# A change to a kernel

A Trainium2 kernel in raw Bass. Each change is traced through the code before it is run; then its result is given, and at the end why.

## The inputs

From the reference program:

~~~python
D_MODEL = 1024
BATCH = 1
SEQ = 256
DEPTH = 2
CHUNK = 64
HEAD_DIM = 64
N_Q_HEADS = D_MODEL // HEAD_DIM
GQA_GROUP = 8
N_KV_HEADS = N_Q_HEADS // GQA_GROUP
WINDOW = 128
WIN_CHUNKS = WINDOW // CHUNK
ROPE_THETA = 10000.0
CONV_CHANNELS = D_MODEL
CONV_WIDTH = 31
D_FF = 2816
FFN_CONV_WIDTH = 3
EPS = 1e-5
NEG_INF = -1e30
ATTN_W = N_Q_HEADS * HEAD_DIM
KV_W = N_KV_HEADS * HEAD_DIM
IN_PROJ = ATTN_W + 2 * KV_W + 2 * CONV_CHANNELS + 2 * D_MODEL
SPLITS = (ATTN_W, ATTN_W + KV_W, ATTN_W + 2 * KV_W, ATTN_W + 2 * KV_W + 2 * CONV_CHANNELS)
kernel_name = 'hybrid_swa_sink_conformer_conv_convffn'
_drawn_inputs = setup_inputs
def setup_inputs(seed: int = 0) -> dict:
    key = jax.random.key(seed)
    ks = jax.random.split(key, 20)
    f32 = jnp.float32
    def nrm(k, shape, scale):
        return jax.random.normal(k, shape, f32) * scale
    x = jax.random.normal(ks[0], (BATCH, SEQ, D_MODEL), f32)
    stream_offset = jax.random.randint(ks[1], (BATCH,), 0, 64, dtype=jnp.int32) * CHUNK
    positions = stream_offset[:, None] + jnp.arange(SEQ, dtype=jnp.int32)[None, :]
    return {
        'x': x,
        'positions': positions,
        'attn_norm_g': 1.0 + nrm(ks[2], (DEPTH, D_MODEL), 0.02),
        'w_in': nrm(ks[3], (DEPTH, D_MODEL, IN_PROJ), D_MODEL ** -0.5),
        'attn_sinks': nrm(ks[4], (DEPTH, N_Q_HEADS), 0.5),
        'w_attn_o': nrm(ks[5], (DEPTH, ATTN_W, D_MODEL), ATTN_W ** -0.5),
        'conv_dw_w': nrm(ks[6], (DEPTH, CONV_WIDTH, CONV_CHANNELS), CONV_WIDTH ** -0.5),
        'conv_dw_b': nrm(ks[7], (DEPTH, CONV_CHANNELS), 0.02),
        'conv_ln_g': 1.0 + nrm(ks[8], (DEPTH, CONV_CHANNELS), 0.02),
        'conv_ln_b': nrm(ks[9], (DEPTH, CONV_CHANNELS), 0.02),
        'w_conv_o': nrm(ks[10], (DEPTH, CONV_CHANNELS, D_MODEL), CONV_CHANNELS ** -0.5),
        'w_out': nrm(ks[11], (DEPTH, D_MODEL, D_MODEL), D_MODEL ** -0.5),
        'ffn_norm_g': 1.0 + nrm(ks[12], (DEPTH, D_MODEL), 0.02),
        'w_ffn_up': nrm(ks[13], (DEPTH, D_MODEL, 2 * D_FF), D_MODEL ** -0.5),
        'ffn_dw_w': nrm(ks[14], (DEPTH, FFN_CONV_WIDTH, 2 * D_FF), FFN_CONV_WIDTH ** -0.5),
        'ffn_dw_b': nrm(ks[15], (DEPTH, 2 * D_FF), 0.02),
        'w_ffn_down': nrm(ks[16], (DEPTH, D_FF, D_MODEL), D_FF ** -0.5),
        'final_norm_g': 1.0 + nrm(ks[17], (D_MODEL,), 0.02),
    }
def setup_inputs(seed=0):
    import zlib
    import numpy as np
    out = dict(_drawn_inputs(seed))
    spreads = {}
    factors = {'attn_norm_g': 4.548,
     'attn_sinks': 8.0,
     'conv_dw_b': 2.673,
     'conv_ln_g': 4.945,
     'conv_ln_b': 5.633,
     'ffn_norm_g': 2.891,
     'ffn_dw_b': 2.8,
     'final_norm_g': 2.871}
    for name, (base, spread) in spreads.items():
        noise = np.random.default_rng([zlib.crc32(name.encode()), seed]).standard_normal(out[name].shape)
        drawn = base * np.exp(spread * noise) if base else spread * noise
        out[name] = __import__('jax').numpy.asarray(drawn.astype(out[name].dtype))
    for name, factor in factors.items():
        out[name] = (out[name] * factor).astype(out[name].dtype)
    return out
~~~

## The kernel

This version passes the check below. Parts that the changes do not touch are left out, as marked.

~~~python
import concourse.bass as bass
from concourse import mybir
from contextlib import ExitStack
DEPTH, D_MODEL, SEQ = 2, 1024, 256
CHUNK, HEAD_DIM, N_HEADS, N_KV = 64, 64, 16, 2
CONV_WIDTH, D_FF = 31, 2816
THETA, EPS = 10000.0, 1e-5
P = 128
NT = D_MODEL // P
T = SEQ
FT = D_FF // P
N_CHUNKS = SEQ // CHUNK
N_PAIRS = N_HEADS // 2
GROUPS = N_CHUNKS * N_KV
GROUP_PAIRS = N_PAIRS // N_KV
BLOCKS = 16
UNIT = BLOCKS * P
RING = 3
U_GLU, U_KV, U_Q, U_GATE = 0, 8, 9, 13
U_AO, U_CO, U_OUT, U_FFN = 21, 25, 29, 33
FFN_STEPS = FT // 2
UNITS = U_FFN + 3 * FFN_STEPS
AHEAD = 2
PIECES = 4
# ... lines 25 to 30 stand in the diff
PA_SINK = PA_CW + NT * CONV_WIDTH
PA_FW = PA_SINK + N_PAIRS
NPAR = PA_FW + 2 * FT * 4
C_FREQ, C_EPS, C_HALFPI, C_GAIN, C_SWAP, C_ID = 0, 1, 2, 4, 20, 148
NCONST, NEARLY = 276, 20
TAPS = CONV_WIDTH
CONV_STEPS = TAPS * NT // 2
ROUNDING = 1.5 * 2.0 ** 23
PI_BELOW = 3.1415925
ANGLE_SCALES = (2 ** 20, 2 ** 10, 1)
TABLE_STEPS = 4 + 5 * len(ANGLE_SCALES)
def pi_parts(scale):
    import numpy as np
    rest, parts = np.float64(2 * np.pi * scale), []
    for _ in range(2):
        unit = 2.0 ** (np.floor(np.log2(rest)) - 11)
        parts.append(float(np.floor(rest / unit) * unit))
        rest = rest - parts[-1]
    return parts + [float(np.float32(rest))]
def hybrid_encoder(nc, x_in, pos_in, const_in, par_in, gf_in, w_in, y_out):
# ... lines 51 to 53 left out
    with ctx:
        def sb(name, shape, dt=f32):
            return ctx.enter_context(nc.sbuf_tensor(name, shape, dt))
        def pb(name):
            return ctx.enter_context(nc.psum_tensor(name, [P, 2, T], f32))
        def sem(name):
            return ctx.enter_context(nc.semaphore(name))
        raw = [sb(f"raw{s}", [P, UNIT]) for s in range(RING)]
        whi = [sb(f"whi{s}", [P, UNIT], f32r) for s in range(RING)]
        wlo = [sb(f"wlo{s}", [P, UNIT], f32r) for s in range(RING)]
        x = sb("x", [P, NT, T])
        hh, hl = sb("hh", [P, NT, T], f32r), sb("hl", [P, NT, T], f32r)
        oh, ol = sb("oh", [P, NT, T], f32r), sb("ol", [P, NT, T], f32r)
        uh, ul = sb("uh", [P, NT, T], f32r), sb("ul", [P, NT, T], f32r)
# ... lines 68 to 73 stand in the diff
        upad = sb("upad", [P, NT, CONV_WIDTH - 1 + T])
        cv = sb("cv", [P, NT, T])
        gate = sb("gate", [P, 2, NT, T])
        qk = sb("qk", [P, 4096])
        qr = qk[0:HEAD_DIM, :].rearrange("p (i c o t) -> p i c o t", i=N_PAIRS, c=N_CHUNKS, o=2)
        sq = qk[:, 0:2048].rearrange("p (n t) -> p n t", n=NT)
        h32 = qk[:, 2048:4096].rearrange("p (n t) -> p n t", n=NT)
        fbuf = qk[:, 2048:4096].rearrange("p (a n t) -> p a n t", a=2, n=4)
        kvraw = sb("kvraw", [P, 2, T])
        kr = sb("kr", [HEAD_DIM, N_KV, T])
        vwin = sb("vwin", [P, N_CHUNKS, P])
        probs = [sb(f"probs{i}", [P, GROUP_PAIRS, P]) for i in range(2)]
        probsT = [sb(f"probsT{i}", [P, GROUP_PAIRS, P]) for i in range(2)]
        top = sb("top", [P, GROUPS, GROUP_PAIRS, 2])
        less_top = sb("less_top", [P, GROUPS, GROUP_PAIRS, 2])
        mass = sb("mass", [P, GROUPS, GROUP_PAIRS, 2])
        whole, share = sb("whole", [P, GROUPS, GROUP_PAIRS]), sb("share", [P, GROUPS, GROUP_PAIRS])
        lnv, rstd = sb("lnv", [P, T]), sb("rstd", [P, T])
# ... lines 92 to 95 left out
        ang, aabs = sb("ang", [P, 2, P])[:, :, :], sb("aabs", [P, 2, P])[:, :, :]
        pu = [pb(f"pu{s}") for s in range(RING)]
        ps = [pb(f"ps{i}") for i in range(2)]
        pt, po, pc = pb("pt"), pb("po"), pb("pc")
        down = [ps[0], ps[1], pt, pc]
        swish = [pt, pc]
        outputs = po[:, 0, :].rearrange("p (b t) -> p b t", b=GROUP_PAIRS)
        raw_in = [sem(f"raw_in{s}") for s in range(RING)]
        piece_in = [[sem(f"piece_in{s}_{p}") for p in range(PIECES)] for s in range(RING)]
        hi_ready = [sem(f"hi_ready{s}") for s in range(RING)]
        lo_ready = [sem(f"lo_ready{s}") for s in range(RING)]
        unit_done = [sem(f"unit_done{s}") for s in range(RING)]
        x_in_s = [sem(f"x_in{p}") for p in range(NT // 2)]
        c_in, matrices_in, pos_s, gf_in_s = sem("const_in"), sem("matrices_in"), sem("pos_in"), sem("gf_in")
        par_in_s = [sem(f"par_in{l}") for l in range(DEPTH)]
# ... lines 111 to 116 stand in the diff
        kv_raw, q_raw, rot_done, rope_ab, rope_done = sem("kv_raw"), sem("q_raw"), sem("rot_done"), sem("rope_ab"), sem("rope_done")
        vt_done, v_ready = sem("vt_done"), sem("v_ready")
        s_done, mx_step, exp_done, den_step, p_ready = sem("s_done"), sem("mx_step"), sem("exp_done"), sem("den_step"), sem("p_ready")
        tr_done, pt_ready, pv_done, oh_ready, ol_ready = sem("tr_done"), sem("pt_ready"), sem("pv_done"), sem("oh_ready"), sem("ol_ready")
        xc_ready, t_ready, silu_ready, uh_ready, ul_ready = sem("xc_ready"), sem("t_ready"), sem("silu_ready"), sem("uh_ready"), sem("ul_ready")
        gate_ready, m_step = sem("gate_ready"), sem("m_step")
        down_zero, down_done, up_ready, f_conv0, f_tap, f_silu, f_ready, fh_ready, fl_ready = [
            sem(n) for n in ("down_zero", "down_done", "up_ready", "f_conv0", "f_tap", "f_silu", "f_ready", "fh_ready", "fl_ready")]
# ... lines 125 to 130 stand in the diff
            return n + PIECES
        def lo_count(s, n):
            return n + POOL_PIECES[s]
        def result_read(l, u):
            if u < U_KV:
                return u_ready, l * NT + u + 1
            if u < U_GATE:
                return rope_ab, l * 10 + 2 * (u - U_KV) + 1
            if u < U_AO:
                return gate_ready, l * NT + u - U_GATE + 1
            if u < U_CO:
                return m_step, l * 12 + u - U_AO + 1
# ... lines 143 to 147 left out
        def _(sp):
            def load_unit(s, at):
                sp.dma_start(raw[s][:, :], w_in[at, :, :].rearrange("a p n -> p (a n)")).then_inc(raw_in[s], 16)
            def load_piece(s, p):
                at = slice(p * PIECE, (p + 1) * PIECE)
# ... lines 153 to 163 left out
            for r in range(1, DEPTH * USES):
                for s in range(RING):
                    sp.wait_ge(lo_ready[s], lo_count(s, r - 1))
                    if r == 1 and POOL_PIECES[s] < PIECES:
                        sp.wait_ge(late_low, PIECES - POOL_PIECES[s])
                    load_unit(s, slice(r * RING + s, r * RING + s + 1))
            for p in range(NT // 2):
                sp.wait_ge(y_ready, 2 * p + 2)
                sp.dma_start(y_out[:, 2 * p:2 * p + 2, :], h32[:, 2 * p:2 * p + 2, :]).then_inc(y_out_s, 16)
            sp.wait_ge(y_out_s, 16 * (NT // 2))
# ... lines 174 to 179 stand in the diff
                nc.gpsimd.tensor_tensor(wlo[s][:, :], raw[s][:, :], whi[s][:, :].bitcast(f32), ALU.subtract).then_inc(lo_ready[s], 1)
            for s in range(RING):
                for p in range(POOL_PIECES[s]):
                    at = slice(p * PIECE, (p + 1) * PIECE)
                    pool.wait_ge(hi_ready[s], p + 1)
                    nc.gpsimd.tensor_tensor(wlo[s][:, at], raw[s][:, at], whi[s][:, at].bitcast(f32), ALU.subtract).then_inc(lo_ready[s], 1)
            for l in range(DEPTH):
                if l > 0:
                    split_low(2, l * USES)
                for r in range(1, U_FFN // RING):
# ... lines 190 to 193 left out
                if l < DEPTH - 1:
# ... lines 195 to 197 left out
        def _(act):
            A = nc.scalar.activation
            act.dma_start(const[:, 0:NEARLY], const_in[:, 0:NEARLY]).then_inc(c_in, 16)
            def split_high(l, s, n):
                act.wait_ge(raw_in[s], (l * USES + n) * 16)
                act.wait_ge(unit_done[s], l * USES + n)
                A(whi[s][:, :], raw[s][:, :], ACT.Copy).then_inc(hi_ready[s], 1)
            def next_high(l, u):
                if u + RING < UNITS:
                    split_high(l, (u + RING) % RING, (u + RING) // RING)
            def high_piece(s, p):
                at = slice(p * PIECE, (p + 1) * PIECE)
                act.wait_ge(piece_in[s][p], 16)
                A(whi[s][:, at], raw[s][:, at], ACT.Copy).then_inc(hi_ready[s], 1)
            def load_roots():
                act.preload_act_table_set("natural_log_exp_and_others")
            def inverse_root(bank, stats, roots, out):
                act.wait_ge(stat_done, stats)
# ... lines 216 to 221 stand in the diff
                    last = A(uh[:, t, :], src[:, t % 2, :], ACT.Copy, scale=gain)
                last.then_inc(uh_ready, 1)
            def high_pair(high, ready, before, p, src):
                act.wait_ge(h32_ready, before + 2 * p + 2)
                A(high[:, 2 * p:2 * p + 2, :], src, ACT.Copy).then_inc(ready, 1)
            def square(p):
                A(sq[:, 2 * p:2 * p + 2, :], x[:, 2 * p:2 * p + 2, :], ACT.Square).then_inc(sq_ready, 1)
            load_roots()
# ... lines 230 to 239 left out
            inverse_root(po[:, 0, :], 1, 1, rstd[:, :])
            for p in range(NT // 2):
                if p < NT // 2 - 1:
                    high_piece(1, p + 1)
                high_pair(hh, hh_ready, 0, p, down[p][:, :, :])
# ... lines 245 to 248 left out
            for l in range(DEPTH):
                par = par_all[:, l * NPAR:(l + 1) * NPAR]
                if l > 0:
                    for p in range(NT // 2):
                        high_pair(hh, hh_ready, l * 2 * NT, p, down[p][:, :, :])
                    split_high(l, 2, 0)
                for i in range(NT):
                    u = U_GLU + i
# ... lines 257 to 262 left out
                    A(kvraw[:, i % 2, :], pu[u % RING][:, 1, :], ACT.Tanh, scale=0.5).then_inc(glu_tanh, 1)
                    if i == NT - 1 and l == 0:
                        act.wait_ge(table, TABLE_STEPS)
                        A(sin[:, :], ang, ACT.Sin).then_inc(act_table, 1)
                        A(cos[:, :], aabs, ACT.Sin, scale=-1.0, bias=const[:, C_HALFPI:C_HALFPI + 1]).then_inc(act_table, 1)
# ... lines 268 to 271 left out
                A(kvraw[:, 0, :], pu[u % RING][:, 0, :], ACT.Copy, scale=HEAD_DIM ** -0.5)
                A(kvraw[:, 1, :], pu[u % RING][:, 1, :], ACT.Copy).then_inc(kv_raw, 1)
                next_high(l, u)
                for i in range(4):
# ... lines 276 to 279 left out
                    A(qraw[i % 2], pu[u % RING][:, :, :], ACT.Copy).then_inc(q_raw, 1)
                    if i == 1:
                        act.wait_ge(vt_done, l + 1)
                        A(vwin[0:CHUNK, 0, :], po[0:CHUNK, 0, 0:P], ACT.Copy).then_inc(v_ready, 1)
                        A(vwin[:, 1:N_CHUNKS, :], po[:, :, :].rearrange("p a (b t) -> p (a b) t", t=P)[:, 1:N_CHUNKS, :], ACT.Copy).then_inc(v_ready, 1)
                    next_high(l, u)
                def evict_transposed(n):
                    act.wait_ge(tr_done, l * GROUPS + n + 1)
                    A(probsT[n % 2][:, :, :], pt[:, :, :].rearrange("p a (b t) -> p (a b) t", t=P), ACT.Copy).then_inc(pt_ready, 1)
                def high_of_o(n):
                    c, g = n % N_CHUNKS, n // N_CHUNKS
                    act.wait_ge(pv_done, l * GROUPS + n + 1)
                    A(oh[:, 4 * g:4 * g + 4, CHUNK * c:CHUNK * c + CHUNK], outputs, ACT.Copy).then_inc(oh_ready, 1)
                def exps(n):
                    keys = CHUNK if n % N_CHUNKS == 0 else P
                    g = n // N_CHUNKS
                    act.wait_ge(mx_step, (l * GROUPS + n) * 3 + 3)
                    scores = ps[n % 2][:, :, :].rearrange("p a (b t) -> p (a b) t", t=P)
                    A(mass[:, n, :, 0], mass[:, n, :, 0], ACT.Exp)
                    for j in range(GROUP_PAIRS):
                        last = A(probs[n % 2][:, j, 0:keys], scores[:, j, 0:keys], ACT.Exp,
                                 bias=less_top[:, n, j, 0:1], accum_out=mass[:, n, j, 1:2])
                    last.then_inc(exp_done, 1)
                def probabilities(n):
                    keys = CHUNK if n % N_CHUNKS == 0 else P
                    act.wait_ge(den_step, (l * GROUPS + n) * 2 + 2)
                    for j in range(GROUP_PAIRS):
                        pr = probs[n % 2][:, j, 0:keys]
                        last = A(pr, pr, ACT.Copy, scale=share[:, n, j:j + 1])
                    last.then_inc(p_ready, 1)
                for i in range(NT):
# ... lines 311 to 314 left out
                    if i >= 2:
                        high_of_o(i - 2)
                    probabilities(i)
                    if i == 4:
                        act.wait_ge(rope_done, l * 10 + 10)
                    act.wait_ge(unit_done[u % RING], finished(l, u))
                    A(gate[:, :, i, :], pu[u % RING][:, :, :], ACT.Tanh, scale=0.5).then_inc(gate_ready, 1)
                    next_high(l, u)
# ... lines 323 to 333 stand in the diff
                for p in range(NT // 2):
                    act.wait_ge(t_ready, l * 4 + p + 1)
                    if p >= 2:
                        act.wait_ge(ul_ready, l * 12 + 4 + p - 1)
                    for t in (2 * p, 2 * p + 1):
                        last = A(swish[p % 2][:, t % 2, :], cv[:, t, :], ACT.Silu, scale=par[:, PA_LG + t:PA_LG + t + 1],
                                 bias=par[:, PA_LB + t:PA_LB + t + 1])
                    last.then_inc(silu_ready, 1)
                next_high(l, U_AO + 3)
                for i in range(4):
                    act.wait_ge(m_step, l * 12 + 4 + 2 * i + 2)
                    A(hh[:, 2 * i:2 * i + 2, :], pu[(U_CO + i) % RING][:, :, :], ACT.Copy, scale=0.5).then_inc(hh_ready, 1)
                    next_high(l, U_CO + i)
                for i in range(4):
                    act.wait_ge(x_ready, l * 8 + i + 1)
# ... lines 349 to 354 stand in the diff
                    act.wait_ge(up_ready, k + 1)
                    if before is not None:
                        act.wait_ge(f_ready, before)
                    for half, col in ((0, gcol), (1, vcol)):
                        A(fbuf[:, ab, half, :], up[:, ab, half, :], ACT.Identity, scale=par[:, col + 2:col + 2 + 1],
                          bias=par[:, col + 3:col + 3 + 1]).then_inc(f_conv0, 1)
                    if split is not None:
                        split()
                    act.wait_ge(f_tap, k * 4 + 3)
                    A(fbuf[:, ab, 2, :], fbuf[:, ab, 0, :], ACT.Silu).then_inc(f_silu, 1)
                def hidden_high(k, ab, parity):
                    act.wait_ge(f_ready, k + 1)
                    A(fh[:, 2 * parity + ab, :], fbuf[:, ab, 3, :], ACT.Copy).then_inc(fh_ready, 1)
                base = l * FT
                hidden_tile(base, 0, PA_FW, PA_FW + FT * 4, None, lambda: next_high(l, U_FFN))
                hidden_high(base, 0, 0)
                hidden_tile(base + 1, 1, PA_FW + 4, PA_FW + FT * 4 + 4, None, lambda: next_high(l, U_FFN + 1))
                hidden_high(base + 1, 1, 0)
                def ffn_step(j, parity, last):
# ... lines 374 to 378 left out
                    hidden_tile(k + 1, 1, col + 4, col + FT * 4 + 4, k, None if last else lambda: split_high(l, 0, j + 12))
                    hidden_high(k + 1, 1, parity)
                    if not last:
# ... lines 382 to 385 left out
                ffn_step(FFN_STEPS - 2, 1, False)
                ffn_step(FFN_STEPS - 1, 0, True)
                if l < DEPTH - 1:
                    for s in range(AHEAD):
                        split_high(l, s, USES)
                load_roots()
                for i in range(4):
                    act.wait_ge(x_ready, l * 8 + 4 + i + 1)
# ... lines 394 to 399 stand in the diff
                        A(x[:, 2 * i:2 * i + 2, :], down[i][:, :, :], ACT.Copy).then_inc(x_kept, 1)
                inverse_root(po[:, 0, :], l * 4 + 5, l * 3 + 4, rstd[:, :])
        @block.vector
        def _(dve):
            V = nc.vector
            V.memset(vwin[CHUNK:P, 0, :], 0.0).then_inc(setup, 1)
            done = [0]
            def step(instruction):
# ... lines 408 to 416 left out
            def gained_low(l, p):
                dve.wait_ge(uh_ready, l * 12 + p + 1)
                for t in (2 * p, 2 * p + 1):
                    gain = const[:, C_GAIN + l * NT + t:C_GAIN + l * NT + t + 1]
                    last = V.scalar_tensor_tensor(ul[:, t, :], down[p][:, t % 2, :], gain, uh[:, t, :].bitcast(f32),
                                                  ALU.mult, ALU.subtract)
                last.then_inc(ul_ready, 1)
            def normalise(l):
                dve.wait_ge(rstd_ready, l * 3 + 1)
                def low(p):
                    dve.wait_ge(hh_ready, l * 8 + p + 1)
                    V.tensor_tensor(hl[:, 2 * p:2 * p + 2, :], down[p][:, :, :],
                                    hh[:, 2 * p:2 * p + 2, :].bitcast(f32), ALU.subtract).then_inc(hl_ready, 1)
# ... lines 430 to 446 left out
            step(V.tensor_copy(pu[2][:, 0, :], pos_i))
            step(V.tensor_scalar(ang, pu[2][:, 0, :], const[:, C_FREQ:C_FREQ + 1], None, ALU.mult))
            angle_reduced(ANGLE_SCALES[0], pu[2][:, 0, :])
            for l in range(DEPTH):
                par = par_all[:, l * NPAR:(l + 1) * NPAR]
                normalise(l)
                if l == 0:
                    for p in range(POOL_PIECES[2], PIECES):
                        at = slice(p * PIECE, (p + 1) * PIECE)
                        dve.wait_ge(hi_ready[2], p + 1)
                        V.tensor_tensor(wlo[2][:, at], raw[2][:, at], whi[2][:, at].bitcast(f32), ALU.subtract).then_inc(late_low, 1)
                dve.wait_ge(unit_done[U_GLU % RING], finished(l, U_GLU))
                V.tensor_tensor(pu[U_GLU % RING][:, :, :], pu[U_GLU % RING][:, :, :],
# ... lines 460 to 469 left out
                def glu(i):
                    u = U_GLU + i
                    dve.wait_ge(glu_tanh, l * NT + i + 1)
                    V.scalar_tensor_tensor(upad[:, i, CONV_WIDTH - 1:], kvraw[:, i % 2, :], 1.0, pu[u % RING][:, 0, :],
                                           ALU.add, ALU.mult).then_inc(u_ready, 1)
                def conv(first, last):
                    for n in range(first, last):
                        pair, k = n // TAPS, n % TAPS
                        for j in range(2):
                            t = 2 * pair + j
                            w = par[:, PA_CW + t * CONV_WIDTH + k:PA_CW + t * CONV_WIDTH + k + 1]
                            sums = pc[:, j, :]
                            if n:
                                dve.wait_ge(conv_step, l * 2 * CONV_STEPS + 2 * n + j - 1)
                            if k == 0:
                                dve.wait_ge(u_ready, l * NT + t + 1)
                                V.tensor_scalar(sums, upad[:, t, 0:T], w, par[:, PA_CB + t:PA_CB + t + 1], ALU.mult, ALU.add).then_inc(conv_step, 1)
                            else:
                                out = sums if k < TAPS - 1 else cv[:, t, :]
                                V.scalar_tensor_tensor(out, upad[:, t, k:k + T], w, sums, ALU.mult, ALU.add).then_inc(conv_step, 1)
                glu(0)
                if l == 0:
                    angle_reduced(ANGLE_SCALES[1], po[:, 1, :])
                    angle_reduced(ANGLE_SCALES[2], po[:, 1, :])
# ... lines 494 to 501 left out
                def rotate(n, src, tiles, scale, outs):
                    a, b = rope_a[:, 0:tiles, :], pt[:, 0:tiles, :]
                    c = cos[:, :].unsqueeze(1).to_broadcast([P, tiles, T])
                    s = sin[:, :].unsqueeze(1).to_broadcast([P, tiles, T])
                    if n:
                        dve.wait_ge(rope_done, l * 10 + 2 * n)
                    V.scalar_tensor_tensor(a, src, scale, c, ALU.mult, ALU.mult).then_inc(rope_ab, 1)
# ... lines 509 to 511 left out
                    for odd in range(2):
                        rows = slice(64 * odd, 64 * odd + 64)
                        split = [v[rows].rearrange("p n (c t) -> p n c t", c=N_CHUNKS) for v in (a, b)]
# ... lines 515 to 517 left out
                rotate(0, pu[U_KV % RING][:, 0:1, :], 1, HEAD_DIM ** -0.5, [kr[:, g:g + 1, :].rearrange("p n (c t) -> p n c t", c=N_CHUNKS) for g in range(N_KV)])
                conv(42, 47)
                for i in range(4):
                    dve.wait_ge(q_raw, l * 4 + i + 1)
                    rotate(1 + i, pu[(U_Q + i) % RING][:, :, :], 2, 1.0, [qr[:, 2 * i:2 * i + 2, :, odd, :] for odd in range(2)])
                    if i < 3:
                        conv(47 + 4 * i, 51 + 4 * i)
                def maxima(n):
                    keys = CHUNK if n % N_CHUNKS == 0 else P
                    scores = ps[n % 2][:, :, :].rearrange("p a (b t) -> p (a b) t", t=P)[:, :, 0:keys]
                    first = (l * GROUPS + n) * 3
                    dve.wait_ge(s_done, l * GROUPS + n + 1)
                    V.tensor_reduce(top[:, n, :, 0], scores, AX.X, ALU.max).then_inc(mx_step, 1)
                    dve.wait_ge(mx_step, first + 1)
                    V.tensor_reduce(less_top[:, n, :, 0], top[:, n, :, :], AX.X, ALU.max, negate=True).then_inc(mx_step, 1)
                    dve.wait_ge(mx_step, first + 2)
                    V.tensor_reduce(mass[:, n, :, 0], less_top[:, n, :, :], AX.X, ALU.add).then_inc(mx_step, 1)
                def denominators(n):
                    keys = CHUNK if n % N_CHUNKS == 0 else P
                    first = (l * GROUPS + n) * 2
                    dve.wait_ge(exp_done, l * GROUPS + n + 1)
                    V.tensor_reduce(whole[:, n, :], mass[:, n, :, :], AX.X, ALU.add).then_inc(den_step, 1)
                    dve.wait_ge(den_step, first + 1)
# ... lines 541 to 543 left out
                def low_of_o(n):
                    c, g = n % N_CHUNKS, n // N_CHUNKS
                    dve.wait_ge(oh_ready, l * GROUPS + n + 1)
                    at = (slice(0, P), slice(4 * g, 4 * g + 4), slice(CHUNK * c, CHUNK * c + CHUNK))
                    V.tensor_tensor(ol[at], outputs, oh[at].bitcast(f32), ALU.subtract).then_inc(ol_ready, 1)
                step_now = 59
                for i in range(GROUPS):
# ... lines 551 to 558 left out
                low_of_o(GROUPS - 2)
                low_of_o(GROUPS - 1)
                def merge_attention(i):
                    u = U_AO + i
# ... lines 563 to 565 left out
                    V.scalar_tensor_tensor(g0, g0, 1.0, pu[u % RING][:, :, :], ALU.add, ALU.mult).then_inc(m_step, 1)
# ... lines 567 to 569 left out
                dve.wait_ge(stat_done, l * 4 + 2)
                for p in range(NT // 2):
                    c2 = cv[:, 2 * p:2 * p + 2, :]
                    V.tensor_tensor(c2, c2, ps[0][:, 0, :].unsqueeze(1).to_broadcast([P, 2, T]), ALU.subtract).then_inc(xc_ready, 1)
                merge_attention(2)
                dve.wait_ge(rstd_ready, l * 3 + 2)
                for p in range(NT // 2):
                    c2 = cv[:, 2 * p:2 * p + 2, :]
                    dve.wait_ge(xc_ready, l * 4 + p + 1)
                    V.tensor_tensor(c2, c2, ps[1][:, 1, :].unsqueeze(1).to_broadcast([P, 2, T]), ALU.mult).then_inc(t_ready, 1)
                for p in range(NT // 2):
                    dve.wait_ge(silu_ready, l * 4 + p + 1)
                    V.tensor_copy(uh[:, 2 * p:2 * p + 2, :], swish[p % 2][:, :, :]).then_inc(uh_ready, 1)
                    dve.wait_ge(uh_ready, l * 12 + 4 + p + 1)
                    V.tensor_tensor(ul[:, 2 * p:2 * p + 2, :], swish[p % 2][:, :, :], uh[:, 2 * p:2 * p + 2, :].bitcast(f32),
# ... lines 585 to 587 left out
                for bank in down:
                    last = V.memset(bank[:, :, :], 0.0)
                last.then_inc(down_zero, 1)
                for i in range(4):
# ... lines 592 to 594 left out
                    y = pu[u % RING][:, :, :]
# ... lines 596 to 599 left out
                    V.scalar_tensor_tensor(hl[:, 2 * i:2 * i + 2, :], y, 0.5, hh[:, 2 * i:2 * i + 2, :].bitcast(f32),
# ... lines 601 to 604 left out
                def input_low(p):
                    dve.wait_ge(uh_ready, l * 12 + 8 + p + 1)
                    V.tensor_tensor(ul[:, 2 * p:2 * p + 2, :], h32[:, 2 * p:2 * p + 2, :],
                                    uh[:, 2 * p:2 * p + 2, :].bitcast(f32), ALU.subtract).then_inc(ul_ready, 1)
                for i in range(4):
# ... lines 610 to 612 left out
                    V.tensor_tensor(x2, pu[u % RING][:, :, :], x2, ALU.add).then_inc(x_ready, 1)
# ... lines 614 to 620 left out
                def scale_up(s, ab, done_value):
                    dve.wait_ge(unit_done[s], done_value)
                    V.tensor_tensor(up[:, ab, :, :], pu[s][:, :, :], rstd[:, :].unsqueeze(1).to_broadcast([P, 2, T]),
                                    ALU.mult).then_inc(up_ready, 1)
                def hidden_tile(k, ab, gcol, vcol):
                    for m in range(4):
# ... lines 627 to 634 left out
                        last = V.scalar_tensor_tensor(acc, up[:, ab, half, 0:T - shift], par[:, col:col + 1], acc,
# ... lines 636 to 643 left out
                scale_up(0, 0, finished(l, U_FFN))
# ... lines 645 to 647 left out
                scale_up(1, 1, finished(l, U_FFN + 1))
                hidden_low(k0, 0, 0)
                hidden_tile(k0 + 1, 1, PA_FW + 4, PA_FW + FT * 4 + 4)
                def ffn_step(j, parity, last):
# ... lines 652 to 660 left out
                    if not last:
# ... lines 662 to 668 left out
                for i in range(4):
# ... lines 670 to 674 left out
                    if l < DEPTH - 1 and i:
                        gained_low(l + 1, i - 1)
                if l < DEPTH - 1:
                    gained_low(l + 1, 3)
            dve.wait_ge(rstd_ready, DEPTH * 3 + 1)
            dve.wait_ge(gf_in_s, 16)
            for t in range(NT):
                V.scalar_tensor_tensor(h32[:, t, :], down[t // 2][:, t % 2, :], gf[:, t:t + 1], rstd[:, :], ALU.mult, ALU.mult).then_inc(y_ready, 1)
        @block.tensor
        def _(pe):
            MM = nc.tensor.matmul
            def product(out, s, block, hi, lo, start, stop, accumulate=False):
                w = slice(block * P, block * P + P)
# ... lines 688 to 712 stand in the diff
                    for k in (2 * p, 2 * p + 1):
                        for m in range(2):
# ... lines 715 to 727 stand in the diff
                def parts_ready(high, high_before, low, low_before):
                    def ready(p):
                        pe.wait_ge(high, high_before + p + 1)
                        pe.wait_ge(low, low_before + p + 1)
                    return ready
                def swap_halves(n, src, tiles):
                    if n:
                        pe.wait_ge(rope_done, l * 10 + 2 * n)
                    MM(pt[:, 0:tiles, :], swap, src, start=True, stop=True).then_inc(rot_done, 1)
                def scores(n):
                    c, g = n % N_CHUNKS, n // N_CHUNKS
                    keys = slice(max(c - 1, 0) * CHUNK, (c + 1) * CHUNK)
                    pe.wait_ge(rope_done, l * 10 + (6 if g == 0 else 10))
                    if n >= 2:
                        pe.wait_ge(exp_done, l * GROUPS + n - 1)
                    bank = ps[n % 2][:, :, :].rearrange("p a (b t) -> p (a b) t", t=P)
                    for j in range(GROUP_PAIRS):
                        last = MM(bank[:, j, 0:keys.stop - keys.start], qr[:, GROUP_PAIRS * g + j, c, :, :],
                                  kr[:, g, keys], start=True, stop=True)
                    last.then_inc(s_done, 1)
                def transpose_probs(n):
                    pe.wait_ge(p_ready, l * GROUPS + n + 1)
                    pe.wait_ge(rope_done, l * 10 + 10)
                    if n:
                        pe.wait_ge(pt_ready, l * GROUPS + n)
                    bank = pt[:, :, :].rearrange("p a (b t) -> p (a b) t", t=P)
                    for j in range(GROUP_PAIRS):
                        last = nc.tensor.transpose(bank[:, j, :], probs[n % 2][:, j, :], ident)
                    last.then_inc(tr_done, 1)
                def values(n):
                    c, g = n % N_CHUNKS, n // N_CHUNKS
                    pe.wait_ge(v_ready, l * 2 + 2)
                    pe.wait_ge(pt_ready, l * GROUPS + n + 1)
                    if n:
                        pe.wait_ge(ol_ready, l * GROUPS + n)
                    for odd in range(2):
                        rows, queries = slice(64 * odd, 64 * odd + 64), slice(CHUNK * odd, CHUNK * odd + CHUNK)
# ... lines 765 to 776 stand in the diff
                        piece_ready(U_GLU, p)
                    elif p == 0:
                        pe.wait_ge(hi_ready[U_GLU], hi_count(l * USES))
                        pe.wait_ge(lo_ready[U_GLU], lo_count(U_GLU, l * USES))
                    pe.wait_ge(uh_ready, l * 12 + p + 1)
                    pe.wait_ge(ul_ready, l * 12 + p + 1)
                def second_parts(p):
                    if l == 0:
                        piece_ready(U_GLU + 1, p)
                    elif p == 0:
                        pe.wait_ge(hi_ready[U_GLU + 1], hi_count(l * USES))
                        pe.wait_ge(lo_ready[U_GLU + 1], lo_count(U_GLU + 1, l * USES))
                    h_ready(p)
                def piece_ready(s, p):
                    pe.wait_ge(hi_ready[s], p + 1)
                    if p < POOL_PIECES[s]:
# ... lines 793 to 804 stand in the diff
                    pe.wait_ge(matrices_in, 16)
                standard(U_KV, hh, hl)
                standard(U_Q, hh, hl)
                pe.wait_ge(kv_raw, l + 1)
                swap_halves(0, kvraw[:, 0:1, :], 1)
                windows = po[:, :, :].rearrange("p a (b t) -> p (a b) t", t=P)
                for c in range(1, N_CHUNKS):
                    nc.tensor.transpose(windows[:, c, :], kvraw[:, 1, CHUNK * (c - 1):CHUNK * (c + 1)], ident)
                nc.tensor.transpose(windows[0:CHUNK, 0, :], kvraw[:, 1, 0:CHUNK], ident).then_inc(vt_done, 1)
                for i in range(4):
                    if i < 3:
                        standard(U_Q + 1 + i, hh, hl)
                    else:
                        scores(0)
                        standard(U_GATE, hh, hl)
# ... lines 820 to 822 left out
                def group_half(i, group):
                    s, n = (U_AO + i) % RING, uses(l, U_AO + i)
                    if group == 0:
                        pe.wait_ge(*result_read(l, U_AO + i - RING))
                        pe.wait_ge(hi_ready[s], hi_count(n))
                        pe.wait_ge(lo_ready[s], lo_count(s, n))
                        pe.wait_ge(oh_ready, l * GROUPS + N_CHUNKS)
                        pe.wait_ge(ol_ready, l * GROUPS + N_CHUNKS)
                    else:
                        pe.wait_ge(oh_ready, l * GROUPS + GROUPS)
                        pe.wait_ge(ol_ready, l * GROUPS + GROUPS)
                    for m in range(2):
                        for k in range(GROUP_PAIRS * group, GROUP_PAIRS * (group + 1)):
                            last = product(pu[s][:, m, :], s, 2 * k + m, oh[:, k, :], ol[:, k, :],
                                           k == 0 and m == 0, k == NT - 1, True)
                    if group == 1:
                        last.then_inc(unit_done[s], 1)
                for i in range(GROUPS):
                    if i + 1 < GROUPS:
                        standard(U_GATE + i + 1, hh, hl)
                    else:
                        group_half(0, 0)
                    transpose_probs(i)
                    if i:
                        values(i - 1)
                    if i + 2 < GROUPS:
# ... lines 849 to 862 stand in the diff
                    standard(U_CO + i, uh, ul, u_parts if i == 0 else None)
# ... lines 864 to 873 stand in the diff
                    for ab in range(2):
                        pe.wait_ge(fh_ready, k + ab + 1)
                        pe.wait_ge(fl_ready, k + ab + 1)
                        tile = 2 * parity + ab
                        for m in range(NT):
                            last = product(down[m // 2][:, m % 2, :], s, NT * ab + m, fh[:, tile, :], fl[:, tile, :], False, True, True)
                    last.then_inc(unit_done[s], 1)
                def ffn_step(j, parity):
# ... lines 882 to 884 left out
                    unit(2, n + 10, uh, ul)
                    pe.wait_ge(up_ready, k)
                    unit(0, n + 11, uh, ul)
# ... lines 888 to 894 left out
                pe.wait_ge(lo_ready[2], lo_count(2, (l + 1) * USES - 1))
                pe.wait_ge(fh_ready, (l + 1) * FT)
                pe.wait_ge(fl_ready, (l + 1) * FT)
                for i in range(4):
                    for m in (2 * i, 2 * i + 1):
                        for ab in range(2):
                            last = product(down[i][:, m % 2, :], 2, NT * ab + m, fh[:, ab, :], fl[:, ab, :], False, True, True)
                    if i < 3:
# ... lines 903 to 913 stand in the diff
    from concourse.bass_utils import run_bass_kernel_spmd
    a = {n: np.ascontiguousarray(v) for n, v in inputs.items()}
    def columns(v):
        v = v.reshape(v.shape[:-1] + (v.shape[-1] // P, P))
        return np.moveaxis(v, -1, 0)
    layers = []
    units = np.zeros((DEPTH * UNITS, P, UNIT), np.float32)
    for l in range(DEPTH):
# ... lines 922 to 973 left out
~~~

## The check

Each version is built for the chip and then run in the instruction-level simulator with its race detector on. The run must end, and the outputs must be finite and agree with the reference within bounds. A version can fail by a data race, a semaphore race, a deadlock, NaN or inf, wrong values, a read of memory that it has not written, or a refusal by the build. The simulator fills memory that was never written with NaN and refuses most reads of bytes that still belong to an earlier tile.

## Change 1, to the kernel above

~~~diff
--- before.py
+++ after.py
@@ -25,6 +25,7 @@
 PIECE = UNIT // PIECES
 POOL_PIECES = (4, 4, 2)
 WARMUPS = 18
+QUARTER = P // 4
 USES = UNITS // RING
 PA_G, PA_CB, PA_LG, PA_LB, PA_FG = 0, 8, 16, 24, 32
 PA_CW = 40
@@ -68,6 +69,7 @@
         fh, fl = oh[:, 0:4, :], ol[:, 0:4, :]
         const = sb("const", [P, NCONST])
         ones = sb("ones", [P, P])
+        quarter = sb("quarter", [P, QUARTER])
         par_all = sb("par_all", [P, DEPTH * NPAR])
         gf = sb("gf", [P, NT])
         cos, sin = sb("cos", [P, T]), sb("sin", [P, T])
@@ -111,6 +113,7 @@
         copied, x_kept, glu_scaled, late_low = sem("copied"), sem("x_kept"), sem("glu_scaled"), sem("late_low")
         setup, table, act_table = sem("setup"), sem("table"), sem("act_table")
         par_ready, pad_zero = sem("par_ready"), sem("pad_zero")
+        quarters_done, quarters_kept = sem("quarters_done"), sem("quarters_kept")
         sq_ready, stat_done, ln_done, rstd_ready = sem("sq_ready"), sem("stat_done"), sem("ln_done"), sem("rstd_ready")
         h32_ready, hh_ready, hl_ready, x_ready = sem("h32_ready"), sem("hh_ready"), sem("hl_ready"), sem("x_ready")
         glu_tanh, u_ready, conv_step = sem("glu_tanh"), sem("u_ready"), sem("conv_step")
@@ -125,6 +128,8 @@
         y_ready, y_out_s = sem("y_ready"), sem("y_out")
         def uses(l, u):
             return l * USES + u // RING
+        def boundary_quarters(l):
+            return po[:, 1, :] if l < DEPTH - 1 else pu[0][:, 0, :]
         def finished(l, u):
             return uses(l, u) + 1
         def hi_count(n):
@@ -174,6 +179,7 @@
         @block.gpsimd
         def _(pool):
             nc.gpsimd.memset(ones[:, :], 1.0 / D_MODEL).then_inc(setup, 1)
+            nc.gpsimd.memset(quarter[:, :], 1.0 / QUARTER).then_inc(setup, 1)
             nc.gpsimd.memset(upad[:, :, 0:CONV_WIDTH - 1], 0.0).then_inc(pad_zero, 1)
             def split_low(s, n):
                 pool.wait_ge(hi_ready[s], hi_count(n))
@@ -216,6 +222,9 @@
                 A(lnv[:, :], bank, ACT.Ln, bias=const[:, C_EPS:C_EPS + 1]).then_inc(ln_done, 1)
                 act.wait_ge(ln_done, roots)
                 A(out, lnv[:, :], ACT.Exp, scale=-0.5).then_inc(rstd_ready, 1)
+            def keep_quarters(bank, n):
+                act.wait_ge(quarters_done, n)
+                A(lnv[:, :], bank, ACT.Copy).then_inc(quarters_kept, 1)
             def gained_high(l, p, src):
                 for t in (2 * p, 2 * p + 1):
                     gain = const[:, C_GAIN + l * NT + t:C_GAIN + l * NT + t + 1]
@@ -323,11 +332,13 @@
                 evict_transposed(GROUPS - 1)
                 high_of_o(GROUPS - 2)
                 high_of_o(GROUPS - 1)
+                keep_quarters(ps[0][:, 1, :], l * 4 + 1)
                 next_high(l, U_AO)
                 next_high(l, U_AO + 1)
                 for p in range(NT // 2):
                     act.wait_ge(xc_ready, l * 4 + p + 1)
                     A(sq[:, 2 * p:2 * p + 2, :], cv[:, 2 * p:2 * p + 2, :], ACT.Square).then_inc(sq_ready, 1)
+                keep_quarters(ps[1][:, 1, :], l * 4 + 2)
                 next_high(l, U_AO + 2)
                 load_roots()
                 inverse_root(ps[1][:, 0, :], l * 4 + 3, l * 3 + 2, ps[1][:, 1, :])
@@ -349,6 +360,7 @@
                     A(sq[:, 2 * i:2 * i + 2, :], x[:, 2 * i:2 * i + 2, :], ACT.Square).then_inc(sq_ready, 1)
                     high_pair(uh, uh_ready, l * 2 * NT + NT, i, h32[:, 2 * i:2 * i + 2, :])
                     next_high(l, U_OUT + i)
+                keep_quarters(po[:, 1, :], l * 4 + 3)
                 load_roots()
                 inverse_root(po[:, 0, :], l * 4 + 4, l * 3 + 3, rstd[:, :])
                 def hidden_tile(k, ab, gcol, vcol, before=None, split=None):
@@ -394,6 +406,7 @@
                     A(sq[:, 2 * i:2 * i + 2, :], down[i][:, :, :], ACT.Square).then_inc(sq_ready, 1)
                     if l < DEPTH - 1:
                         gained_high(l + 1, i, down[i][:, :, :])
+                keep_quarters(boundary_quarters(l), l * 4 + 4)
                 if l < DEPTH - 1:
                     for i in range(4):
                         act.wait_ge(ul_ready, (l + 1) * 12 + i + 1)
@@ -688,25 +701,36 @@
                 MM(out, whi[s][:, w], hi, start=start, stop=False, skip_group_check=accumulate)
                 MM(out, whi[s][:, w], lo, start=False, stop=False, skip_group_check=accumulate)
                 return MM(out, wlo[s][:, w], hi, start=False, stop=stop, skip_group_check=accumulate)
-            def unit(s, uses_before, hi, lo, ready=None, between=None):
+            def unit(s, uses_before, hi, lo, ready=None, between={}):
                 pe.wait_ge(hi_ready[s], hi_count(uses_before))
                 pe.wait_ge(lo_ready[s], lo_count(s, uses_before))
                 for m in range(2):
-                    if m == 1 and between is not None:
-                        between()
                     for k in range(NT):
+                        if (m, k) in between:
+                            between[m, k]()
                         if ready is not None and m == 0 and k % 2 == 0:
                             ready(k // 2)
                         last = product(pu[s][:, m, :], s, 2 * k + m, hi[:, k, :], lo[:, k, :], k == 0, k == NT - 1)
                 last.then_inc(unit_done[s], 1)
-            def sum_pair(bank, src, p, sem, value):
+            def sum_pair(bank, src, p, first, sem, value):
                 pe.wait_ge(sem, value)
                 for t in (2 * p, 2 * p + 1):
-                    last = MM(bank, ones[:, :], src[:, t, :], start=(t == 0), stop=(t == NT - 1), skip_group_check=True)
+                    last = MM(bank, ones[:, :], src[:, t, :], start=first and t == 2 * p, stop=(t == NT - 1), skip_group_check=True)
                 if p == NT // 2 - 1:
                     last.then_inc(stat_done, 1)
-                return last
-            pe.wait_ge(setup, 2)
+            def sum_quarters(bank, src, tiles, last_tiles, sem, value):
+                pe.wait_ge(sem, value)
+                for t in tiles:
+                    rows = slice(QUARTER * (t % 4), QUARTER * (t % 4) + QUARTER)
+                    last = MM(bank[rows, :], quarter[:, :], src[:, t, :], start=(t < 4), stop=True, skip_group_check=True)
+                if last_tiles:
+                    last.then_inc(quarters_done, 1)
+            def add_quarters(bank, n, first, last):
+                pe.wait_ge(quarters_kept, n)
+                total = MM(bank, ones[:, :], lnv[:, :], start=first, stop=last, skip_group_check=True)
+                if last:
+                    total.then_inc(stat_done, 1)
+            pe.wait_ge(setup, 3)
             def paired_unit(s, hi, lo, before, sums):
                 for p in range(NT // 2):
                     before(p)
@@ -715,13 +739,13 @@
                             last = product(pu[s][:, m, :], s, 2 * k + m, hi[:, k, :], lo[:, k, :], k == 0 and m == 0, k == NT - 1, True)
                     if p == NT // 2 - 1:
                         last.then_inc(unit_done[s], 1)
-                    for q in sums[p]:
-                        sum_pair(po[:, 0, :], sq, q, sq_ready, sums[4] + q + 1)
+                    if p in sums:
+                        sums[p]()
             for _ in range(WARMUPS):
                 MM(pu[1][:, 0, 0:P], ones[:, :], ones[:, :], start=True, stop=True)
             swap, ident = const[:, C_SWAP:C_SWAP + P], const[:, C_ID:C_ID + P]
             for l in range(DEPTH):
-                def standard(u, hi, lo, ready=None, between=None):
+                def standard(u, hi, lo, ready=None, between={}):
                     if u >= RING:
                         pe.wait_ge(*result_read(l, u - RING))
                     unit(u % RING, uses(l, u), hi, lo, ready, between)
@@ -765,12 +789,10 @@
                         last = MM(outputs[rows, :, :], vwin[:, c, HEAD_DIM * g:HEAD_DIM * g + HEAD_DIM],
                                   probsT[n % 2][:, :, queries], start=True, stop=True)
                     last.then_inc(pv_done, 1)
-                def mean_pair(p):
-                    if p == 0:
-                        pe.wait_ge(exp_done, l * GROUPS + GROUPS - 1)
-                    sum_pair(ps[0][:, 0, :], cv, p, conv_step, (l * (NT // 2) + p + 1) * 2 * TAPS)
-                def square_pair(p):
-                    sum_pair(ps[1][:, 0, :], sq, p, sq_ready, l * 12 + 4 + p + 1)
+                def convolved(p):
+                    return conv_step, (l * (NT // 2) + p + 1) * 2 * TAPS
+                def squared(n):
+                    return sq_ready, l * 12 + n
                 h_ready = parts_ready(hh_ready, l * 8, hl_ready, l * 8)
                 def first_parts(p):
                     if l == 0:
@@ -793,12 +815,22 @@
                         pe.wait_ge(lo_ready[s], p + 1)
                     else:
                         pe.wait_ge(late_low, p + 1 - POOL_PIECES[s])
-                paired_unit(U_GLU, uh, ul, first_parts, ((0,), (1, 2, 3), (), (), 0) if l == 0 else ((2,), (3,), (), (), l * 12))
-                paired_unit(U_GLU + 1, hh, hl, second_parts, ((), (), (), (), 0))
+                def first_sum():
+                    sum_pair(po[:, 0, :], sq, 0, True, *squared(1))
+                def first_rest():
+                    for p in range(1, NT // 2):
+                        sum_pair(po[:, 0, :], sq, p, False, *squared(p + 1))
+                def quarters_of_third():
+                    sum_quarters(boundary_quarters(l - 1), sq, range(4, 6), True, *squared(3))
+                def rest_of_sum():
+                    add_quarters(po[:, 0, :], l * 4, True, False)
+                    sum_pair(po[:, 0, :], sq, 3, False, *squared(4))
+                paired_unit(U_GLU, uh, ul, first_parts, {0: first_sum, 1: first_rest} if l == 0 else {0: quarters_of_third, 1: rest_of_sum})
+                paired_unit(U_GLU + 1, hh, hl, second_parts, {})
                 for i in range(2, NT):
                     if l == 0 and i == 2:
                         pe.wait_ge(table, 7)
-                        paired_unit(U_GLU + i, hh, hl, lambda p: piece_ready(U_GLU + 2, p), ((), (), (), (), 0))
+                        paired_unit(U_GLU + i, hh, hl, lambda p: piece_ready(U_GLU + 2, p), {})
                     else:
                         standard(U_GLU + i, hh, hl)
                 if l == 0:
@@ -849,14 +881,17 @@
                         scores(i + 2)
                 group_half(1, 0)
                 values(GROUPS - 1)
-                for p in range(3):
-                    mean_pair(p)
+                pe.wait_ge(exp_done, l * GROUPS + GROUPS - 1)
+                sum_quarters(ps[0][:, 1, :], cv, range(0, 4), False, *convolved(1))
+                sum_quarters(ps[0][:, 1, :], cv, range(4, 6), True, *convolved(2))
                 group_half(0, 1)
                 group_half(1, 1)
-                mean_pair(3)
-                standard(U_AO + 2, oh, ol)
-                for p in range(NT // 2):
-                    square_pair(p)
+                add_quarters(ps[0][:, 0, :], l * 4 + 1, True, False)
+                sum_pair(ps[0][:, 0, :], cv, 3, False, *convolved(3))
+                standard(U_AO + 2, oh, ol, None, {
+                    (1, 0): lambda: sum_quarters(ps[1][:, 1, :], sq, range(0, 4), False, *squared(6)),
+                    (1, 4): lambda: sum_quarters(ps[1][:, 1, :], sq, range(4, 8), True, *squared(8))})
+                add_quarters(ps[1][:, 0, :], l * 4 + 2, True, True)
                 standard(U_AO + 3, oh, ol)
                 u_parts = parts_ready(uh_ready, l * 12 + 4, ul_ready, l * 12 + 4)
                 for i in range(4):
@@ -864,10 +899,12 @@
                 merged = parts_ready(hh_ready, l * 8 + 4, hl_ready, l * 8 + 4)
                 for i in range(4):
                     standard(U_OUT + i, hh, hl, merged if i == 0 else None)
-                    if i >= 1:
-                        sum_pair(po[:, 0, :], sq, i - 1, sq_ready, l * 12 + 8 + i)
+                    if i == 2:
+                        sum_quarters(po[:, 1, :], sq, range(0, 4), False, *squared(10))
                 scaled = parts_ready(uh_ready, l * 12 + 8, ul_ready, l * 12 + 8)
-                standard(U_FFN, uh, ul, scaled, lambda: sum_pair(po[:, 0, :], sq, 3, sq_ready, l * 12 + 12))
+                standard(U_FFN, uh, ul, scaled, {
+                    (1, 0): lambda: sum_quarters(po[:, 1, :], sq, range(4, 8), True, *squared(12)),
+                    (1, 6): lambda: add_quarters(po[:, 0, :], l * 4 + 3, True, True)})
                 pe.wait_ge(down_zero, l + 1)
                 standard(U_FFN + 1, uh, ul)
                 def down_unit(s, k, parity):
@@ -903,11 +940,11 @@
                         last.then_inc(down_done, 1)
                     else:
                         last.then_inc(unit_done[2], 1)
-                    if i >= 2:
-                        sum_pair(po[:, 0, :], sq, i - 2, sq_ready, l * 12 + 12 + i - 1)
+                sum_quarters(boundary_quarters(l), sq, range(0, 4), l == DEPTH - 1, *squared(14))
                 if l == DEPTH - 1:
-                    for p in (2, 3):
-                        sum_pair(po[:, 0, :], sq, p, sq_ready, l * 12 + 12 + p + 1)
+                    sum_pair(po[:, 0, :], sq, 2, True, *squared(15))
+                    add_quarters(po[:, 0, :], l * 4 + 4, False, False)
+                    sum_pair(po[:, 0, :], sq, 3, False, *squared(16))
 def kernel(**inputs):
     import numpy as np
     import concourse.bacc as bacc
~~~

### Trace

1. Hunks in order.
 - `QUARTER = 32`; SBUF `quarter` [128, 32] fp32 (128 bytes per partition); semaphores `quarters_done`, `quarters_kept`; `boundary_quarters(l)` gives `po[:, 1, :]` for layer 0 and `pu[0][:, 0, :]` for layer 1.
 - Pool: one more memset that increments `setup`.
 - ACT: `keep_quarters` copies a PSUM half into `lnv`, at four places per layer (targets l*4+1 to l*4+4).
 - PE: `between` becomes a dict keyed (m, k). `sum_pair` gets `first`. `sum_quarters` and `add_quarters` are new. The `setup` wait becomes 3. `paired_unit` takes a dict.
 - PE call sites: start of layer, `cv` means in `ps[0]`, squares in `ps[1]`, FFN norm in `po`, end of layer.

2. Arithmetic. `MM(bank[rows, :], quarter[:, :], src[:, t, :])` gives 32 equal rows, each holding the partition sum over 32. `add_quarters` multiplies by `ones` (1/1024) over 128 rows. Each quadrant contributes 32·(sum/32)/1024 = sum/1024. Tiles t and t+4 add in quadrant t%4. The mean is right.

3. Operands. The output starts at partitions 0, 32, 64, 96 with M=32 and K=128. The Trainium skill's TensorE page allows those column tile positions, and all share one row tile, so the PSUM page's warning about different row tiles in one bank does not apply. N=256 fp32 fits. `lnv` and `ones` are both fp32 in SBUF. The ACT copy from PSUM to SBUF is legal.

4. Written bits. Each `pb` tensor is 2·256·4 = 2048 bytes, one bank, so halves 0 and 1 share zero regions. Could a start in half 0 wipe quarters still accumulating in half 1? The PSUM page says `first_mm` clears the bank's bits in the quadrants written, not the data.
 - `ps[0]`: t=0..3 start their own quadrants, t=4,5 accumulate, and only then `add_quarters(ps[0][:, 0, :], ..., True, False)` starts half 0.
 - `ps[1]` and the FFN use of `po`: 0..3, then 4..7, then the add with start. The interleaved `product` calls go to `pu` banks.
 - Layer boundary: tiles 0..3 go into `po[:, 1, :]` at the end of layer 0, tiles 4,5 in layer 1, with no `po` start between. `rest_of_sum` starts half 0 only after the copy.
 - Last layer: `sum_pair(po..., 2, True)` starts `po` while the quarters are in `pu[0]`, another bank.
 Every sum keeps its bits.

5. Coverage. The boundary sum of layer 0 holds 0..3 plus 4,5, then pair 3 directly. The last layer holds 4,5 directly, 0..3 by quarters, then 6,7. The `cv` mean holds 0..5 by quarters and 6,7 directly. All four quadrants are written before any `keep_quarters` reads 128 partitions, so there is no unwritten read.

6. `quarters_done`. In layer 0 `ps[0]` makes 1, `ps[1]` 2, the FFN 3. The end-of-layer call has `l == DEPTH - 1` false, so no increment; `quarters_of_third` in layer 1 makes 4. Layer 1 then makes 5, 6, 7, and its end call makes 8. ACT waits for 1,2,3,4 and 5,6,7,8. `rest_of_sum` with l=1 waits for `quarters_kept` 4, and the final add for 8. The counts match.

7. `stat_done`. `first_rest` makes 1. In layer 0 `sum_pair` p=3 on `cv` makes 2, the `ps[1]` add 3, the FFN add 4. `rest_of_sum` makes 5, layer 1 makes 6,7,8, the end 9. ACT waits for l*4+3, l*4+4, l*4+5, and DVE for l*4+2. These agree.

8. `squared` and `convolved`. The old waits for `ps[1]` were l*12+5..8; now 6 covers pairs 0,1 and 8 all four. For U_OUT, 10 and 12. For the end, 14, 15, 16, and layer 1's 12+3 = 15 is pair 2. `convolved(1)` with l=0 is 124, which is two pairs of 62 increments; `convolved(2)` is 186, `convolved(3)` 248. Each wait covers its tiles.

9. Could `lnv` be overwritten while PE reads it? The second copy waits for `quarters_done` l*4+2, incremented by a matmul behind the `ps[0]` add in PE order, and matmuls complete in program order. The Ln writes wait for `stat_done`, from matmuls at or behind the add. The copy at a boundary follows an Exp read on ACT itself, with ACT's waits for `up_ready` between; DVE raises `up_ready` only after it has waited for that Exp's `rstd_ready`.

10. Bank collisions. ACT reads `ps[0][:, 1, :]` while PE runs `group_half` into `pu`; the next `ps[0]` write waits for `quarters_kept`. DVE reads the mean in `ps[0]` only after `stat_done`. The first `ps[0]` quarter waits for `exp_done` l*8+7, that is group 6, its last even user. For `ps[1]`, `values(GROUPS - 1)` waited for `pt_ready` 8, behind exps(7) on ACT. For `po[:, 1, :]` PE works in `pu[0]` until the add. The Exp result in `ps[1][:, 1, :]` is written after `stat_done`, past the quarters.

11. Is `pu[0]` free at the end of layer 1? PE has waited for `fh_ready` and `fl_ready` at (l+1)*FT, and the last hidden tiles follow DVE's `scale_up` reads of `pu[0]`. No later unit uses it.

12. Deadlock, mean. ACT's first copy needs only conv pairs 0..2 and `exp_done`, which PE previously also awaited before `group_half(0, 1)`. ACT's `high_of_o(GROUPS - 1)` precedes it, so `group_half` has its `oh`.

13. Deadlock, variance. Inside U_AO+2 PE waits for squares. DVE's xc loop comes before `merge_attention(2)` and needs `stat_done` l*4+2, given before this unit. ACT's squares come after `next_high` of U_AO and U_AO+1, both complete. At (1, 4) PE signals, ACT copies, and only then does `next_high(l, U_AO + 2)` wait for that unit. No cycle.

14. Deadlock, FFN. The m=0 pass needs `uh`/`ul`, whose ACT part is issued before the copy. U_FFN weights (slot 0) are split in `next_high(l, U_OUT + 1)`, also earlier. At (1, 6) PE waits for a copy that needs only (1, 0).

15. Deadlock, boundary. ACT waits for 4 from layer 1's `paired_unit`, p=0. That needs `uh_ready` 13 (`gained_high`, already issued), `ul_ready` 13 (`gained_low`, which needs only `uh_ready`), and hi/lo of slot 0, whose `split_high(l, s, USES)` comes before. The p=1 step needs `ul_ready` 14, from DVE alone. It closes.

16. `sq` reuse. Squares at U_OUT follow the wait for `stat_done` l*4+3, behind the `ps[1]` reads. End squares follow l*4+4. Layer 1's `qr` writes follow `rstd_ready`, behind `stat_done` 5.

17. `setup`: vwin, ones and quarter give exactly 3, and PE waits for all. Whether another engine waits on `setup` stands in left-out lines.

18. Space. Printed tensors: weights 73728; x and six others 57344; const, ones, par, gf, cos/sin 7472; upad 9152; cv 8192; gate and qk 32768; kvraw, kr, vwin 6144; probs 8192; small ones 1024; lnv/rstd 2048; ang/aabs 2048. That is 208112, plus 128 is 208240, against about 212,800. Lines 92 to 95 are left out, so the total cannot be formed; growth is 128 bytes.

19. Weighing. No fault was found. The riskiest new access is the `lnv` copy of `po[:, 1, :]` across the layer boundary, closed by `pe.wait_ge(quarters_kept, n)` and by no `po` start in between. Residual risks are the unseen space total and unseen waits. The forecast is that it passes.

Verdict before the run: it passes the check (chance of passing: 84 in 100).

### Result

The version passed the check. It also gave the right result on a Trainium2 chip.

## Why change 1 passed

A near version failed with a data race:

~~~text
PsumBankConflict: PSUM bank conflict (core 0): Activation READ(po) and the earlier PE WRITE(po) both use PSUM bank 6, partitions 0-31, and nothing orders them: the earlier instruction is PE instruction #6609 and engine Activation is only synchronized with PE instructions through #6607.
Prior Instruction I-11667 :  PE Matmult out=[dt.float32@po_set:[[512, 128], [1, 256]]] in=[dt.float32@qk_set+1280:[[4096, 128], [1, 256]], dt.float32@ones_set:[[128, 128], [1, 128]]] start_tensor_calc=False stop_tensor_calc=False tile_size=(128, 128) tile_position=(0, 0) 
[cut]
~~~

From that version to this one:

~~~diff
--- before.py
+++ after.py
@@ -129,4 +129,6 @@
         def uses(l, u):
             return l * USES + u // RING
+        def boundary_quarters(l):
+            return po[:, 1, :] if l < DEPTH - 1 else pu[0][:, 0, :]
         def finished(l, u):
             return uses(l, u) + 1
@@ -405,5 +407,5 @@
                     if l < DEPTH - 1:
                         gained_high(l + 1, i, down[i][:, :, :])
-                keep_quarters(po[:, 1, :], l * 4 + 4)
+                keep_quarters(boundary_quarters(l), l * 4 + 4)
                 if l < DEPTH - 1:
                     for i in range(4):
@@ -820,5 +822,5 @@
                         sum_pair(po[:, 0, :], sq, p, False, *squared(p + 1))
                 def quarters_of_third():
-                    sum_quarters(po[:, 1, :], sq, range(4, 6), True, *squared(3))
+                    sum_quarters(boundary_quarters(l - 1), sq, range(4, 6), True, *squared(3))
                 def rest_of_sum():
                     add_quarters(po[:, 0, :], l * 4, True, False)
@@ -939,5 +941,5 @@
                     else:
                         last.then_inc(unit_done[2], 1)
-                sum_quarters(po[:, 1, :], sq, range(0, 4), l == DEPTH - 1, *squared(14))
+                sum_quarters(boundary_quarters(l), sq, range(0, 4), l == DEPTH - 1, *squared(14))
                 if l == DEPTH - 1:
                     sum_pair(po[:, 0, :], sq, 2, True, *squared(15))
~~~

The sum most easily broken is the last one. After `sum_quarters(boundary_quarters(l), sq, range(0, 4), l == DEPTH - 1, *squared(14))` increments `quarters_done`, ACT may copy the quarters. PE meanwhile goes on to `sum_pair(po[:, 0, :], sq, 2, True, *squared(15))` with no wait for that copy. `po[:, 0, :]` and `po[:, 1, :]` are halves of one 2048-byte bank.

In the near version the quarters lay in `po[:, 1, :]`. The message names a PE write of `po` from `qk_set+1280`. That is 5·256, so `sq` tile 5, the second matmul of pair 2, with `start_tensor_calc=False`. ACT was synchronized only through #6607, which fits the last quarter matmul. The ACT read is likely `keep_quarters(po[:, 1, :], l * 4 + 4)`.

Here `pu[0][:, 0, :]` takes the last layer's quarters, so copy and pair 2 use different banks. Pair 3 follows `add_quarters`, behind `quarters_kept`.

In layer 0 `po[:, 1, :]` stays safe: the quarters finish in `quarters_of_third`, and PE then works in `pu[0]` until `rest_of_sum` waits for `quarters_kept`.

The deciding rule is in the message and in the Trainium skill's PSUM page: two engines must not use one bank and quadrant at once, even at different columns. The near version on a chip: not run.

The trace in hindsight. The forecast was right. Step 4 placed the last layer's quarters in `pu[0]`, "another bank", but used this only for written bits. Step 11 showed `pu[0]` free. Step 10 checked collisions for `ps[0]`, `ps[1]` and the `po` uses that are followed by `pu[0]` work, yet never set the last copy against `sum_pair(..., 2, True, ...)`, the pair that raced in the near version. Step 19 therefore named the layer boundary as the riskiest access. The result settles the doubts of steps 17 and 18 about unseen `setup` waits and the unseen space total, since the version built and ran.

To carry over. When a partial sum in PSUM is handed to another engine for copying, check which bank the producer's next matmuls write before it waits for that copy. A different half of the same bank does not separate them.
